# A change to a kernel

A Trainium2 kernel in raw Bass. Each change is traced through the code before it is run; then its result is given, and at the end why.

## The inputs

From the reference program:

~~~python
D_MODEL = 2048
BATCH = 1
SEQ = 512
DEPTH = 1
MEM_LEN = 256
MIX_W = D_MODEL
LRU_W = MIX_W // 4
LRU_BLOCKS = 4
LRU_CONV = 4
LRU_C = 8.0
ML_W = 3 * MIX_W // 8
ML_HEADS = 4
ML_DH = ML_W // ML_HEADS
ML_QKV_BLOCK = 4
ML_CONV = 4
ML_CHUNK = 128
MO_W = MIX_W - LRU_W - ML_W
MO_HEADS = 6
MO_DH = MO_W // MO_HEADS
MOBA_BLOCK = 256
MOBA_TOPK = 3
MOBA_Q_CHUNK = 16
XA_HEADS = 4
XA_DH = 128
XA_W = XA_HEADS * XA_DH
RMS_EPS = 1e-6
LN_EPS = 1e-5
NEG_INF = -1e30
SPLIT_SIZES = (LRU_W, LRU_W, ML_W, ML_W, ML_W, ML_HEADS, ML_HEADS, MO_W, MO_W, MO_W, MO_W)
IN_COLS = sum(SPLIT_SIZES)
SPLIT_POINTS = tuple(int(v) for v in np.cumsum(SPLIT_SIZES)[:-1])
N_MEM = 256
EPS = 1e-6
NEG = -1e30
POOL_WINDOWS = (2, 4, 8, 16)
POOL_GROUPS = 4
POOL_GW = D_MODEL // 8
POOL_W = POOL_GROUPS * POOL_GW
SWA_CONFIGS = ((128, 1), (512, 4), (2048, 16))
SWA_GROUPS = 3
SWA_HPG = 4
SWA_HEADS = SWA_GROUPS * SWA_HPG
HEAD_DIM = 128
SWA_QKV = SWA_HEADS * HEAD_DIM
BLK = 128
GLA_HEADS = 4
def setup_inputs(seed=0):
    out = dict(first_inputs(seed))
    for name, value in second_inputs(seed + 1).items():
        if name != "x":
            out[name + "_2"] = value
    return out
def setup_inputs(seed=0):
    import zlib
    import numpy as np
    out = dict(_drawn_inputs(seed))
    spreads = {}
    factors = {'lru_ba': 8.0,
     'lru_bx': 8.0,
     'ml_conv_b': 3.846,
     'ml_bi': 8.0,
     'ml_norm_g': 5.972,
     'xa_norm_g': 8.0,
     'mem_norm_g': 8.0,
     'g_mem_2': 8.0,
     'pool_scale_2': 21.849,
     'w_alpha_2': 4.757,
     'b_alpha_2': 8.0,
     'g_gla_2': 8.0,
     'w_br_swa_2': 3.183}
    for name, (base, spread) in spreads.items():
        noise = np.random.default_rng([zlib.crc32(name.encode()), seed]).standard_normal(out[name].shape)
        drawn = base * np.exp(spread * noise) if base else spread * noise
        out[name] = jnp.asarray(drawn.astype(out[name].dtype))
    for name, factor in factors.items():
        out[name] = (out[name] * factor).astype(out[name].dtype)
    return out
~~~

## The kernel

This version passes the check below. Parts that the changes do not touch are left out, as marked.

~~~python
from contextlib import ExitStack
import concourse.bass as bass
from concourse import mybir
ALU = mybir.AluOpType
ACT = mybir.ActivationFunctionType
AX = mybir.AxisListType.X
F32 = mybir.dt.float32
F32R = mybir.dt.float32r
U32 = mybir.dt.uint32
P = 128
T = 512
NT = T // P
D = 2048
KT = D // P
# ... lines 15 to 28 left out
MO_HEADS, XA_HEADS, SWA_GROUPS, SWA_HPG, MEM_HEADS = 6, 4, 3, 4, 4
GLA_HEADS, GLA_DK, GLA_DV, GLA_CHUNK = 4, 128, 256, 64
# ... lines 31 to 40 left out
H4, Q2 = {}, {}
_h = _q = 0
for _name, _dh, _dq in PHASES:
    H4[_name], Q2[_name] = _h // RING, _q // 2
# ... lines 45 to 60 left out
CAUSAL = [(0, t + 1) for t in range(NT)]
# ... lines 62 to 66 left out
        self.sem, self.names = sem, names.split()
# ... lines 68 to 72 left out
        self.eng, self.sem, self.base, self.n = eng, sem, 0, 0
# ... lines 74 to 81 left out
        self.before = self.base + self.n
# ... lines 83 to 86 left out
def build(nc, a, out, stop=None):
    with ExitStack() as ctx:
        base = (nc.sbuf_base + 63) // 64 * 64
        place = [base]
        def take(size):
            at = place[0]
            place[0] += (size + 63) // 64 * 64
            return at
        def at(name, shape, offset, dt=F32):
# ... lines 96 to 117 left out
        ht_hi = at("ht_hi", [P, KT, T], ht_hi_at, F32R)
# ... lines 119 to 123 left out
        xy = at("xy", [P, KT, T], xy_at)
# ... lines 125 to 144 left out
        S = [psum(f"s{i}") for i in range(4)]
# ... lines 146 to 150 left out
        hi_done, lo_done, half_done = sem("hi_done"), sem("lo_done"), sem("half_done")
        part_done = sem("part_done")
        bank_free = [sem("bank_free0"), sem("bank_free1")]
        ht_ready, yh_ready = sem("ht_ready"), sem("yh_ready")
# ... lines 155 to 161 left out
        def events(name, names):
            return Events(sem(name), names)
        x_spill = nc.dram_tensor("x_spill", (KT, P, T), F32, kind="Internal").ap()
        x3_spill = nc.dram_tensor("x3_spill", (T, D), F32, kind="Internal").ap()
        def wait(eng, ev, name, task=0):
            eng.wait_ge(ev.sem, ev.value(name, task))
# ... lines 168 to 204 left out
        a_l, a_pt = mo("a_l", [P, 1280]), mo("a_pt", [P, 1280])
        a_o = mo("a_o", [P, T])
# ... lines 207 to 217 left out
        gf_row = at("gf_row", [P, D], m_at)
        lr_at = m_at + 7 * 2048
        lr_raw, lr_w = at("lr_raw", [P, KT, 16], lr_at), at("lr_w", [P, KT * 32 + 96], lr_at + 1024, F32R)
        x3u = at("x3u", [P, NT, T], lr_at + 4096 + 64)
        n_diag = at("n_diag", [P, NT, P], o_at)
        g_vt = at("g_vt", [P, NT, GLA_HEADS * GLA_DV], xy_at)
        gl = Region((kv1_at, kv1_at + 8192), (m_at + 32768, m_end), (xy_at + 16384, xy_at + 32768))
        g_kkt, g_at, g_mask = [gl(f"g_{n}", [P, NT, P]) for n in "kkt at mask".split()]
# ... lines 226 to 229 left out
        g_o = at("g_o", [P, NT, GLA_DV], gl.stretches[2][0])
        g_kt, g_kk, g_x, g_b, g_e, g_y, g_qt = [gl(f"g_{n}", [P, T]) for n in "kt kk x b e y qt".split()]
# ... lines 232 to 236 left out
        yh = at("yh", [P, 8, T], m_at, F32R)
        yl = at("yl", [P, 8, T], m_at + 16384, F32R)
        y_f = at("y_f", [P, 8, T], m_at + 16384)
# ... lines 240 to 247 left out
        p_w = at("p_w", [P, 4, 2, 2, P], kv1_at)
# ... lines 249 to 257 left out
        c_l = at("c_l", [P, 1024], kv1_at)
        c_pt = at("c_pt", [P, 1024], kv1_at + 4096)
        x3t = at("x3t", [P, NT, D], m_at)
        g_row = at("g_row", [P, D], m_at + 32768)
        y_tok = at("y_tok", [P, NT, D], xy_at)
# ... lines 263 to 266 left out
        HT_MEM, HT_X, HT_Y, HT_X1, HT_U, HT_H2, HT_MERGED = range(0, 7 * KT, KT)
        Z_X, Z_X1 = range(0, 2 * KT, KT)
        YH_XA, YH_GLA, YH_SWA, YH_MEM, YH_POOL, YH_END = 0, 4, 12, 16, 20, 28
# ... lines 270 to 277 left out
        att_o, att_ok, att_ot, att_y, att_vt, att_vc = [sem(f"att_{n}") for n in
                                                        "out out_kept out_t y v_t v_copied".split()]
        att_k = sem("att_k")
        norm_sum, norm_root, norm_t, norm_hi = [sem(f"norm_{n}") for n in "sum root t hi".split()]
        norm_sq, norm_acc = sem("norm_sq"), sem("norm_acc")
        pro_pe, pro_act, pro_dve = events("pro_pe", "params"), events("pro_act", "sq root"), \
            events("pro_dve", "params rstd")
# ... lines 285 to 288 left out
        lru_pe, lru_act, lru_dve = events("lru_pe", "gates"), events("lru_act", "z i t root"), \
            events("lru_dve", "xc s y")
        mlg_in, mlg_hi, mlg_ready, mlg_done = [sem(f"mlg_{n}") for n in "in hi ready done".split()]
        mlg_pe, mlg_act, mlg_dve = events("mlg_pe", "gates g sold"), events("mlg_act", "ln rows gc"), \
            events("mlg_dve", "rows sold")
        ml_pe = events("ml_pe", "qk0 v0 qk1 v1 qk2 v2 o0 o1 st0 o2 kt0 num0 st1 cu0 "
                       "kt1 num1 st2 cu1 st3 kt2 num2 cu2 num3 y0 y1 y2")
        ml_act = events("ml_act", "th0 q0 th1 vt0 q1 th2 vt1 q2 o0 vt2 o1 o2 e0 kts0 tot0 z0 e1 "
                        "kts1 tot1 z1 e2 e3 kts2 tot2 z2 tot3 root")
        ml_dve = events("ml_dve", "uc0 k0 v0 uc1 k1 v1 uc2 k2 v2 ot0 ot1 se0 ot2 c0 se1 c1 se2 se3 c2 hn y")
        gla_pe = events("gla_pe", "kk at kv o ot")
# ... lines 300 to 306 stand in the diff
        x3_kept, x3_out, x2_ms, x2_root = [sem(n) for n in "x3_kept x3_out x2_ms x2_root".split()]
        r_diag, r_pe, r_kept = [sem(n) for n in "r_diag r_pe r_kept".split()]
        comb_act = events("comb_act", "z w")
        comb_dve = events("comb_dve", "m")
        mem_act = events("mem_act", "z")
        moz_act = events("moz_act", "z")
        merge_th = [sem("merge_th0"), sem("merge_th1")]
        pool_pe, pool_act, pool_dve = events("pool_pe", "mix"), events("pool_act", "z0 hi0 z1 hi1"), \
            events("pool_dve", "p y0 y1")
        ml_gate, ml_conv, ml_var = events("ml_gate", "rows"), sem("ml_conv"), sem("ml_var")
# ... lines 317 to 319 left out
        gate_rows, gate_sel = xy[:, 9, :], small[:, 40:48]
# ... lines 321 to 339 left out
        def _(sp):
            def half(b, j, src, n=P, ks=8, off=0, s=None):
# ... lines 342 to 344 left out
                dst = raw[:, slot, :].rearrange("p (k n) -> p k n", n=P)[:, off:off + ks, 0:n]
# ... lines 346 to 417 left out
            for kt in range(KT):
                sp.wait_ge(lo_done, th(H4["gv"], kt) - RING)
                sp.dma_start(raw[:, kt % RING, :], w2[kt * P:kt * P + P, C_GV:C_GV + HALF]).then_inc(
# ... lines 421 to 505 left out
        def _(pe):
            def bank_wait(b, q):
                need(pe, bank_free[q % 2], b + q // 2)
            def accumulate(b, j, dst, kts, kk, hi, lo, cols, first, last, fresh=None, done=True, step=1, part=False):
                slot = j % RING
                pe.wait_ge(lo_done, th(b, j))
                for n, kt in enumerate(kts):
                    if fresh is not None:
                        pe.wait_ge(fresh[0], fresh[1] + kt + 1)
# ... lines 515 to 520 left out
                if not part:
                    ins.then_inc(half_done if done else part_done, 1)
# ... lines 523 to 530 left out
            def first_units(b, qb, q, fresh):
                bank_wait(qb, q)
                bank_wait(qb, q + 1)
                for kt in range(KT):
# ... lines 535 to 537 left out
                    pe.wait_ge(ht_ready, fresh + kt + 1)
                    for u in range(2):
                        slot = 2 * u + part
                        wh, wl = [w[:, slot, n * P:(n + 1) * P] for w in (w_hi, w_lo)]
                        for m, (w, x) in enumerate(((wh, ht_hi), (wh, ht_lo), (wl, ht_hi))):
                            ins = pe.matmul(proj[(q + u) % 2][:], w, x[:, kt, :], start=kt == 0 and m == 0,
                                            stop=kt == KT - 1 and m == 2)
                            if (kt, u, m) in ((7, 0, 2), (15, 0, 2), (15, 1, 0), (15, 1, 2)):
                                ins.then_inc(half_done, 1)
# ... lines 547 to 600 left out
            def narrow(dst, w, n, fresh=None):
                for kt in range(KT):
                    if fresh is not None:
                        pe.wait_ge(ht_ready, fresh + kt + 1)
# ... lines 605 to 616 left out
            for pr in range(ML_PAIRS):
# ... lines 618 to 641 left out
                def ml_o(x):
                    wait(pe, ml_act, f"o{x}", pr)
                    wait(pe, ml_act, "vt2", pr)
                    if x:
                        wait(pe, ml_dve, f"ot{x - 1}", pr)
# ... lines 647 to 769 left out
            def out_t(n, o):
                pe.wait_ge(att_ok, n + 2)
                transposes(TB[0], blocks(o)).then_inc(att_ot, 1)
# ... lines 773 to 777 left out
            def moba_head(b, qb, i, before, last=False):
                unit(b, 0, qb, 0)
                if before:
                    out_t(i - 1, a_o)
                else:
                    ml_out(ML_PAIRS - 1)
                unit(b, 2, qb, 1)
                taken(qb, 0)
                v_t((att_y, i + 1), a_v)
                unit(b, 4, qb, 2)
                taken(qb, 1)
                scores(i, a_q, a_k, CAUSAL, i * 3, lambda: taken(qb, 2))
                unit(b, 6, qb, 3)
                if not last:
                    moba_values(i)
            def moba_values(i):
                pe.wait_ge(att_vc, i + 1)
                values(i, a_l, a_pt, tok(a_vt), CAUSAL)
            moba_head(H4["moba"], Q2["moba"], 0, False)
            with pe.Fori(1, MO_HEADS - 1) as i:
                moba_head(i * 2 + H4["moba"], i * 2 + Q2["moba"], i, True)
            n = MO_HEADS - 1
            moba_head(n * 2 + H4["moba"], n * 2 + Q2["moba"], n, True, True)
# ... lines 801 to 810 stand in the diff
                    unit(H4[name], 0, Q2[name], 0, fresh=fresh)
                unit(H4[name], 2, Q2[name], 1)
                with pe.Fori(1, KT // 2) as i:
                    unit(i + H4[name], 0, i + Q2[name], 0)
                    unit(i + H4[name], 2, i + Q2[name], 1)
            wide("wout", None)
# ... lines 817 to 821 left out
            b, qb, wb = H4["xq"], Q2["xq"], H4["xwo"]
# ... lines 823 to 847 left out
            def xwo_part(kt):
                for q in range(2):
                    if kt == 0:
                        bank_wait(Q2["xwo"], q)
                    accumulate(wb, 0, proj[q][:], [kt], q + 2 * kt, o_hi, o_lo, (0, T), kt == 0, kt == 3,
                               (yh_ready, YH_XA), part=kt < 3, done=q == 1)
# ... lines 854 to 856 left out
            pe.wait_ge(att_y, MO_HEADS + 1)
# ... lines 858 to 861 left out
            unit(b, 6, qb, 3, among=lambda: out_t(A_XA, b_o))
            pe.wait_ge(yh_ready, YH_XA + 1)
            xa_values(1)
            xa_scores(2)
            out_t(A_XA + 1, b_o)
            xwo_part(0)
            pe.wait_ge(yh_ready, YH_XA + 2)
            xa_values(2)
            xa_scores(3)
            out_t(A_XA + 2, b_o)
            xwo_part(1)
            pe.wait_ge(yh_ready, YH_XA + 3)
            xa_values(3)
            xwo_part(2)
            out_t(A_XA + 3, b_o)
            xwo_part(3)
            def x2_rows(g):
                pe.wait_ge(bank_free[0], Q2["xwo"] + 2 * g + 2)
                pe.wait_ge(bank_free[1], Q2["xwo"] + 2 * g + 2)
                for t in range(NT):
                    if g:
                        pe.wait_ge(x3_kept, 4 * g - 3 + t)
                    transposes(S[t], [xy[:, 4 * g + n, t * P:(t + 1) * P] for n in range(4)]).then_inc(x2_t, 1)
# ... lines 885 to 890 left out
            def v_rows(blk, t, kts):
                for kt in kts:
                    pe.wait_ge(lo_done, th(H4["gv"], kt))
                    pe.wait_ge(ht_ready, HT_U + kt + 1)
                    wh, wl = [w[:, kt % RING, blk * T:blk * T + T] for w in (w_hi, w_lo)]
                    for m, (x, w) in enumerate(((ht_hi, wh), (ht_lo, wh), (ht_hi, wl))):
                        ins = pe.matmul(VB[blk][t][:], x[:, kt, t * P:(t + 1) * P], w, start=kt == 0 and m == 0,
                                        stop=kt == KT - 1 and m == 2)
                    if blk == 1 and t == NT - 1:
                        ins.then_inc(half_done, 1)
                return ins
            v_rows(0, 0, [0])
            v_rows(0, 1, [0])
            bank_wait(Q2["gv"], 0)
            v_rows(0, 2, [0])
            bank_wait(Q2["gv"], 1)
            v_rows(0, 3, [0])
            x2_rows(3)
            for kt in range(1, 4):
                for t in range(NT):
                    v_rows(0, t, [kt])
            for t in range(2):
                pe.wait_ge(x3_kept, 13 + t)
                v_rows(1, t, range(4))
            pe.wait_ge(x3_kept, 16)
            pe.wait_ge(r_diag, NT)
# ... lines 917 to 925 stand in the diff
                        v_rows(blk, t, [kt])
            for blk in range(2):
                for t in range(NT):
                    ins = v_rows(blk, t, [KT - 2, KT - 1])
# ... lines 930 to 934 left out
            def gla_o(i):
                wait(pe, gla_dve, "st", i)
# ... lines 937 to 948 left out
                ins.then_inc(gla_pe.sem, 1)
            def gla_out(i):
                wait(pe, gla_dve, "o", i)
                for x in range(2):
                    ins = transposes(S[1 + x], [g_o[:, t, x * P:(x + 1) * P] for t in range(NT)])
                ins.then_inc(gla_pe.sem, 1)
            def gla_scores(i):
                wait(pe, gla_dve, "kk", i)
                transposes(TB[0], blocks(g_kk)).then_inc(gla_pe.sem, 1)
# ... lines 958 to 960 left out
                ins.then_inc(gla_pe.sem, 1)
            def gla_states(i):
# ... lines 963 to 968 left out
                ins.then_inc(gla_pe.sem, 1)
# ... lines 970 to 973 left out
            for i in range(GLA_HEADS):
                last = i == GLA_HEADS - 1
# ... lines 976 to 987 left out
                unit(b, 4, qb, 2, among=(lambda: gla_scores(i)) if last else None)
                if last:
# ... lines 990 to 994 left out
                if last:
# ... lines 996 to 998 left out
            def merge(name, yh0, behind=None):
# ... lines 1000 to 1003 left out
                def four(i, begun=True, last=False):
                    b, qb = i * 3 + b0, i * 4 + q0
                    for t in range(4):
                        if t < 3 or not last:
                            unit(b, 2 + 3 * t, qb, 2 * t + 2)
                        if not t and not begun:
                            pe.wait_ge(yh_ready, yh0 + 8)
                        branch(b, 4 + 3 * t if t < 3 or not last else 11, qb, 2 * t + 1)
# ... lines 1012 to 1022 left out
            def swa_head(b, qb, i, before):
                for g in range(SWA_GROUPS + 1):
                    n = i * 3 + A_SWA + g
                    geo = (WINDOW, CAUSAL, CAUSAL)[g % 3]
# ... lines 1027 to 1029 left out
                    if g:
                        pe.wait_ge(att_vc, i * 3 + MO_HEADS + g)
                        values(n - 1, w_l, w_pt, tok(w_vt), (WINDOW, CAUSAL, CAUSAL)[g - 1])
# ... lines 1033 to 1039 left out
                    scores(n, w_q, w_k, geo, i * 9 + 3 * (MO_HEADS + g), lambda: taken(qb, 3 * g + 2))
# ... lines 1041 to 1046 left out
            for i in range(MEM_HEADS):
# ... lines 1048 to 1054 left out
                if i:
                    out_t(i - 1 + A_MEM, c_o)
                taken(qb, 0)
                scores(i + A_MEM, c_q, k2[:, i, :], FULL)
            def merge_sm_four(i, first):
                b, qb = i * 5 + H4["merge_sm"], i * 8 + Q2["merge_sm"]
                for t in range(4):
                    unit(b, 5 * t, qb, 4 * t)
                    if first and t == 0:
                        mem_values(MEM_HEADS - 1)
# ... lines 1065 to 1073 stand in the diff
            with pe.Fori(1, 4) as i:
                merge_sm_four(i, False)
            for g in range(POOL_GROUPS):
# ... lines 1077 to 1079 left out
                if g:
                    wait(pe, pool_dve, "y1", g - 1)
# ... lines 1082 to 1089 left out
            def y2_rows(fb, t, kp):
                j = 8 * fb + kp
                pe.wait_ge(lo_done, th(H4["wout2"], j))
                for kk in range(2):
                    k = 2 * kp + kk
                    wh, wl = [w[:, j % RING, kk * T:kk * T + T] for w in (w_hi, w_lo)]
                    for m, (x, w) in enumerate(((ht_hi, wh), (ht_lo, wh), (ht_hi, wl))):
                        ins = pe.matmul(BANKS[fb % 2][t][:], x[:, k, t * P:(t + 1) * P], w, start=k == 0 and m == 0,
                                        stop=k == KT - 1 and m == 2)
                if t == NT - 1:
                    ins.then_inc(half_done, 1)
# ... lines 1101 to 1118 left out
        def _(act):
            link = Chain(act, act_chain)
            last_half = NH
            def ahead(b, j, halves=2, extra=None):
                for d in range(halves):
                    jj = j + d + 2
                    if isinstance(b, int) and 4 * b + jj >= last_half:
                        return
                    slot = jj % RING
                    act.wait_ge(raw_ready[slot], 16 * (b + jj // RING) + 16)
                    if extra is not None and extra[0] == d:
                        act.wait_ge(mem_half_ready, extra[1])
                    need(act, half_done, th(b, jj) - RING)
                    act.activation(w_hi[:, slot, :], raw[:, slot, :], ACT.Copy).then_inc(hi_done, 1)
            def unit_in(b, j):
                act.wait_ge(half_done, th(b, j))
# ... lines 1135 to 1153 left out
            for k in range(KT):
                act.wait_ge(memt_pe, k + 1)
                link.inc(act.activation(ht_hi[:, k, 0:M], S[k % 4][:, 0:M], ACT.Copy, scale=col("mem_norm_g", k)))
                act.activation(ht_hi[:, k, M:T], S[k % 4][:, M:T], ACT.Copy, scale=col("g_mem", k)).then_inc(memt_hi, 1)
# ... lines 1158 to 1163 left out
            def kv(b, qb, i, ks):
                ahead(b, 0)
                unit_in(b, 1)
                act.activation((k1, k2)[ks][:, i, :], proj[0][:, 0:M], ACT.Copy).then_inc(bank_free[0], 1)
# ... lines 1168 to 1181 left out
            def highs(done, base, among={}):
                act.wait_ge(half_done, done)
                for k in range(KT):
# ... lines 1185 to 1187 left out
                    act.activation(ht_hi[:, k, :], nt["t"][k % 2][:], ACT.Copy).then_inc(norm_hi, 1)
# ... lines 1189 to 1240 left out
            for pr in range(ML_PAIRS):
# ... lines 1242 to 1291 left out
                def ml_exp(c):
                    wait(act, ml_pe, f"st{c}", pr)
# ... lines 1294 to 1300 left out
                def ml_kts(c):
                    wait(act, ml_pe, f"kt{c}", pr)
# ... lines 1303 to 1381 left out
            def exps(n, st, l, geo, masked):
                offs = [sum(g[1] for g in geo[:t]) * P for t in range(NT)]
                for t, (b0, nb) in enumerate(geo):
                    act.wait_ge(att_l, n * 4 + t + 1)
                    lt = l[:, offs[t]:offs[t] + nb * P]
                    act.activation(lt, lt if masked else S[t][:, 0:nb * P], ACT.Exp, bias=st[:, t:t + 1],
                                   accum_out=st[:, 4 + t:5 + t]).then_inc(att_e, 1)
            def copies(n, pt, geo):
                offs = [sum(g[1] for g in geo[:t]) * P for t in range(NT)]
# ... lines 1391 to 1396 stand in the diff
                unit_in(b, 1)
                act.activation(a_v[:], proj[0][:], ACT.Copy).then_inc(bank_free[0], 1)
                ahead(b, 2)
                unit_in(b, 3)
                act.activation(a_q[:], proj[1][:], ACT.Copy, scale=HEAD_SCALE).then_inc(bank_free[1], 1)
                act.wait_ge(att_vt, i + 1)
                act.wait_ge(att_ok, i + 1)
                act.activation(a_vt[:], TB[0][:], ACT.Copy).then_inc(att_vc, 1)
# ... lines 1405 to 1410 stand in the diff
                if not last:
                    copies(i, a_pt, CAUSAL)
            moba_head(H4["moba"], 0, True)
            with act.Fori(1, MO_HEADS - 1) as i:
# ... lines 1415 to 1428 stand in the diff
            def wout_iter(b, qb, i, x_back, begun=False, us=range(2)):
                for u in us:
# ... lines 1431 to 1436 left out
                    squares(xy[:, n, :], n_sq[:], n + Z_X1)
            wout_iter(H4["wout"], Q2["wout"], 0, True, True)
            with act.Fori(1, KT // 2 - 1) as i:
                wout_iter(i + H4["wout"], i + Q2["wout"], i, True)
            def x1_highs(ks):
                for k in ks:
                    act.activation(ht_hi[:, k, :], xy[:, k, :], ACT.Copy, scale=col("xa_norm_g", k)).then_inc(norm_hi, 1)
# ... lines 1444 to 1454 stand in the diff
                act.wait_ge(att_s, 4 * (A_XA + h))
                act.activation(b_q[:], proj[h % 2][:], ACT.Copy, scale=HEAD_SCALE).then_inc(bank_free[h % 2], 1)
# ... lines 1457 to 1469 left out
            ahead(H4["xq"], 2)
# ... lines 1471 to 1475 left out
            ahead(H4["xq"], 4)
# ... lines 1477 to 1479 left out
            ahead(H4["xq"], 6)
# ... lines 1481 to 1504 left out
            for n in range(KT + 1):
# ... lines 1506 to 1520 left out
                if n < KT:
                    act.wait_ge(bank_free[n % 2], Q2["xwo"] + n // 2 + 1)
                    act.activation(ht_hi[:, n, :], xy[:, n, :], ACT.Copy, scale=col("g_pre", n)).then_inc(norm_hi, 1)
# ... lines 1524 to 1544 left out
            for k in range(KT):
# ... lines 1546 to 1549 left out
                act.activation(ht_hi[:, k, :], nt["t"][k % 2][:], ACT.Copy).then_inc(norm_hi, 1)
            v_kept(1)
            act.wait_ge(x3_out, 64)
            def merge(name, branch, parts=("first", "rest")):
                b0, q0 = H4[name], Q2[name]
                def gate(b, j, q, n, t):
                    unit_in(b, j + 1)
# ... lines 1557 to 1560 left out
                def four(i, last=False):
                    b = i * 3 + b0
                    for t in range(4):
                        if t < 3 or not last:
                            ahead(b, 2 + 3 * t, 3)
                            gate(b, 2 + 3 * t, i * 4 + q0 + t, i * 4 + (t + 1), t + 1)
                if "first" in parts:
                    gate(b0, 0, q0, 0, 0)
                if "rest" in parts:
                    with act.Fori(0, 3) as i:
                        four(i)
                    four(3, True)
# ... lines 1573 to 1579 stand in the diff
                act.activation(g_z[:, x, :], proj[x][:], ACT.Tanh, scale=0.5).then_inc(gla_act.sem, 1)
            def gla_root(i):
                wait(act, gla_pe, "o", i)
# ... lines 1583 to 1590 left out
            def gla_kkt(i):
                wait(act, gla_pe, "kk", i)
# ... lines 1593 to 1608 left out
            for i in range(GLA_HEADS):
                last = i == GLA_HEADS - 1
                b = H4["gla"] + 2 * i
                if i:
                    ahead(b, 0)
                    gla_gate(i - 1, 1)
                    unit_in(b, 1)
                    ahead(b, 2)
                    gla_root(i - 1)
                    unit_in(b, 3)
# ... lines 1619 to 1627 stand in the diff
                    gla_gate(i, 0)
                else:
                    gla_gate(i, 0)
# ... lines 1631 to 1633 left out
                if not last:
# ... lines 1635 to 1639 left out
            merge("merge_g", 2, ("first",))
# ... lines 1641 to 1648 left out
            def swa_head(b, i, before):
                for g in range(SWA_GROUPS + 1):
                    n = i * 3 + A_SWA + g
                    geo = (WINDOW, CAUSAL, CAUSAL)
                    u = 3 * g
                    ahead(b, 6 * g)
                    unit_in(b, 6 * g + 1)
                    if g:
                        copies(n - 1, w_pt, geo[g - 1])
                    if g == SWA_GROUPS:
                        break
                    if g == 0:
                        if before:
                            swa_high(i - 1)
                        act.wait_ge(yh_ready, i + YH_SWA)
                    act.activation(w_v[:], proj[u % 2][:], ACT.Copy).then_inc(bank_free[u % 2], 1)
                    ahead(b, 6 * g + 2)
                    unit_in(b, 6 * g + 3)
                    act.activation(w_q[:], proj[(u + 1) % 2][:], ACT.Copy, scale=HEAD_SCALE).then_inc(bank_free[(u + 1) % 2], 1)
                    act.wait_ge(att_vt, i * 3 + MO_HEADS + g + 1)
# ... lines 1669 to 1684 left out
            for i in range(MEM_HEADS):
# ... lines 1686 to 1689 left out
                unit_in(b, 1)
                act.wait_ge(att_s, (i + A_MEM) * 4)
                act.activation(c_q[:], proj[0][:], ACT.Copy, scale=HEAD_SCALE).then_inc(bank_free[0], 1)
                if i:
                    copies(i - 1 + A_MEM, c_pt, FULL)
                ahead(b, 2)
                unit_in(b, 3)
                if i > 1:
                    act.wait_ge(yh_ready, i - 1 + YH_MEM)
# ... lines 1699 to 1701 left out
            def merge_sm_gate(b, qb, i, t, x):
                unit_in(b, 5 * t + 1 + 2 * x)
# ... lines 1704 to 1714 left out
            act.wait_ge(yh_ready, YH_MEM + n)
# ... lines 1716 to 1730 left out
            for g in range(POOL_GROUPS):
                for u in range(4):
# ... lines 1733 to 1738 left out
                    else:
                        x = u - 2
                        if g or x:
                            act.wait_ge(yh_ready, YH_POOL + 2 * g + x)
# ... lines 1743 to 1748 left out
            act.wait_ge(half_done, 4 * H4["wout2"] - 2)
            act.wait_ge(merged_done, 1)
            for k in range(KT):
# ... lines 1752 to 1755 left out
                act.activation(ht_hi[:, k, :], xy[:, k, :], ACT.Copy, scale=0.5).then_inc(norm_hi, 1)
# ... lines 1757 to 1790 left out
        def _(dve):
            link = Chain(dve, dve_chain)
            MUL, ADD, SUB, MAX, MIN = ALU.mult, ALU.add, ALU.subtract, ALU.max, ALU.min
            def unit_in(b, j):
                dve.wait_ge(half_done, th(b, j))
# ... lines 1796 to 1823 left out
            for k in range(KT):
# ... lines 1825 to 1828 left out
                dve.scalar_tensor_tensor(ht_lo[:, k, M:T], S[k % 4][:, M:T], col("g_mem", k),
                                         ht_hi[:, k, M:T].bitcast(F32), MUL, SUB).then_inc(ht_ready, 1)
# ... lines 1831 to 1868 left out
            def low(t, base, ht0, k):
                dve.wait_ge(norm_hi, ht0 - KT + k + 1)
                dve.wait_ge(norm_t, base + k + 1)
                dve.tensor_tensor(ht_lo[:, k, :], t[k % 2][:], ht_hi[:, k, :].bitcast(F32), SUB).then_inc(ht_ready, 1)
# ... lines 1873 to 1897 left out
            def lru_back(qb, i):
# ... lines 1899 to 1910 left out
                dve.scalar_tensor_tensor(xy[:, i, :], l_sz[:], 0.5, l_tr[:], MUL, MUL).then_inc(lru_dve.sem, 1)
# ... lines 1912 to 1947 left out
            for pr in range(ML_PAIRS):
# ... lines 1949 to 2030 left out
                if pr == 0:
# ... lines 2032 to 2044 left out
                    last = r_r[0:4, :].rearrange("p (c n) -> p c n", n=P)[:, :, P - 1]
                    link(dve.tensor_tensor(m_sm[0:4, 8:12], m_sm[0:4, 0:4], last, ADD))
# ... lines 2047 to 2083 left out
                for x in range(3):
                    wait(dve, ml_pe, f"y{x}", pr)
                    t = xy[:, 4 + 3 * pr + x, :]
# ... lines 2087 to 2094 left out
            def logits(n, st, l, geo, strip=None, slope=None, s0=0):
                offs = [sum(g[1] for g in geo[:t]) * P for t in range(NT)]
                for t, (b0, nb) in enumerate(geo):
# ... lines 2098 to 2104 left out
                    dve.tensor_reduce(st[:, t:t + 1], src, AX, MAX, negate=True).then_inc(att_l, 1)
# ... lines 2106 to 2109 left out
            def out_tokens(n, st, o):
                dve.wait_ge(att_o, n + 1)
                link(dve.reciprocal(st[:, 8:12], st[:, 4:8]))
                for t in range(NT):
                    ins = dve.tensor_scalar(o[:, t * P:(t + 1) * P], S[0][:, t * P:(t + 1) * P], st[:, 8 + t:9 + t], None, MUL)
                    if t < NT - 1:
                        link.inc(ins)
                ins.then_inc(att_ok, 1)
            link(dve.tensor_scalar(a_strip[:], dist[:], 0.0, MASKED, ALU.is_gt, MUL))
# ... lines 2119 to 2128 stand in the diff
            def moba_y(i):
                dve.wait_ge(att_ot, i + 1)
# ... lines 2131 to 2141 stand in the diff
                    hi = ht_hi[:, k, :].bitcast(F32)
                    if scale is None:
                        ins = dve.tensor_tensor(ht_lo[:, k, :], x[:, k, :], hi, SUB)
# ... lines 2145 to 2151 stand in the diff
            dve.wait_ge(ht_ready, HT_Y + KT)
            phase_end()
            link(dve.memset(n_acc[:], 0.0))
            def x1_tile(b, i, u):
                n = i * 2 + u
                unit_in(b, 2 * u + 1)
                dve.wait_ge(tile_in[u], i * 16 + 16)
                dve.tensor_tensor(xy[:, n, :], proj[u][:], n_x[u][:], ADD).then_inc(bank_free[u], 1)
# ... lines 2160 to 2163 left out
            def x1_lows(ks):
                for k in ks:
                    dve.wait_ge(norm_hi, HT_X1 - KT + k + 1)
                    dve.scalar_tensor_tensor(ht_lo[:, k, :], xy[:, k, :], col("xa_norm_g", k), ht_hi[:, k, :].bitcast(F32),
                                             MUL, SUB).then_inc(ht_ready, 1)
            with dve.Fori(0, KT // 2 - 1) as i:
                for u in range(2):
                    x1_tile(i + H4["wout"], i, u)
                    x1_sum(i * 2 + u)
# ... lines 2173 to 2182 stand in the diff
                dve.wait_ge(yh_hi, y_from)
                dve.tensor_tensor(lo, y, hi.bitcast(F32), SUB).then_inc(yh_ready, 1)
            def xa_logits(h):
# ... lines 2186 to 2221 left out
            def u_low(k):
                dve.wait_ge(norm_hi, HT_U - KT + k + 1)
                dve.scalar_tensor_tensor(ht_lo[:, k, :], xy[:, k, :], col("g_pre", k), ht_hi[:, k, :].bitcast(F32),
                                         MUL, SUB).then_inc(ht_ready, 1)
            for n in range(KT):
# ... lines 2227 to 2230 left out
                if n % 2:
                    unit_in(H4["xwo"], n // 2)
                else:
                    dve.wait_ge(part_done, n // 2 + 1)
                dve.tensor_tensor(xy[:, n, :], proj[n % 2][:], xy[:, n, :], ADD).then_inc(bank_free[n % 2], 1)
# ... lines 2236 to 2261 left out
            def v_kept(blk):
                for t in range(2, NT):
                    if blk == 1 and t == NT - 1:
                        unit_in(H4["gv"], KT - 1)
# ... lines 2266 to 2271 left out
            for k in range(KT):
                if k == KT - 2:
                    v_kept(0)
                dve.wait_ge(half_done, th(H4["gv"], k))
                if k >= 2:
                    dve.wait_ge(ht_ready, HT_H2 + k - 1)
                dve.scalar_tensor_tensor(t[k % 2][:], xy[:, k, :], col("g_pre", k), n_rstd[:], MUL, MUL).then_inc(norm_t, 1)
# ... lines 2279 to 2288 left out
            def gla_state(i):
                wait(dve, gla_pe, "kv", i)
# ... lines 2291 to 2298 left out
                ins.then_inc(gla_dve.sem, 1)
            def gla_y(i):
# ... lines 2301 to 2303 left out
                for p2 in range(4):
                    o = (S[0], TB[0])[p2 // 2][:, (p2 % 2) * 256:(p2 % 2) * 256 + 256]
                    ins = dve.tensor_scalar(g_o[:, p2, :], o, g_rs[:, p2:p2 + 1], None, MUL)
# ... lines 2307 to 2316 stand in the diff
                    dve.tensor_tensor(yl[:, 2 * i + x, :], y, yh[:, 2 * i + x, :].bitcast(F32), SUB).then_inc(yh_ready, 1)
            def gla_decay(i):
                dve.wait_ge(gla_ln, i + 1)
# ... lines 2320 to 2328 left out
            for i in range(GLA_HEADS):
                last = i == GLA_HEADS - 1
# ... lines 2331 to 2335 left out
                unit_in(b, 1)
                if i:
                    wait(dve, gla_pe, "o", i - 1)
# ... lines 2339 to 2351 stand in the diff
                if last:
                    gla_gate(i, 0)
                else:
                    gla_decay(i + 1)
            n = GLA_HEADS - 1
# ... lines 2357 to 2362 stand in the diff
                taken(qb, 2 * t)
                dst = xy[:, n, :] if first else e_tmp[:]
                dve.scalar_tensor_tensor(dst, e_th[t % 2][:], 1.0, proj[1][:], ADD, MUL).then_inc(bank_free[1], 1)
                if not first:
                    dve.wait_ge(bank_free[1], qb + t + 1)
                    link(dve.tensor_tensor(xy[:, n, :], xy[:, n, :], e_tmp[:], ADD))
# ... lines 2369 to 2391 left out
            geo = (WINDOW, CAUSAL, CAUSAL)
            with dve.Fori(0, SWA_HPG) as i:
                link.enter(i, 38)
                b, qb = i * 5 + H4["swa"], i * 5 + Q2["swa"]
                for g in range(SWA_GROUPS + 1):
# ... lines 2397 to 2403 left out
                    unit_in(b, 6 * g + 5)
# ... lines 2405 to 2445 left out
            dve.wait_ge(yh_ready, YH_SWA + 4)
# ... lines 2447 to 2470 left out
            dve.wait_ge(yh_ready, YH_MEM + 4)
# ... lines 2472 to 2494 left out
            for g in range(POOL_GROUPS):
# ... lines 2496 to 2512 left out
                for x in range(2):
# ... lines 2514 to 2521 left out
                    dve.scalar_tensor_tensor(yl[:, 2 * g + x, :], p_z[:], 0.5, yh[:, 2 * g + x, :].bitcast(F32), MUL, SUB
                                             ).then_inc(yh_ready, 1)
            dve.wait_ge(yh_ready, YH_END)
# ... lines 2525 to 2588 left out
~~~

## The check

Each version is built for the chip and then run in the instruction-level simulator with its race detector on. The run must end, and the outputs must be finite and agree with the reference within bounds. A version can fail by a data race, a semaphore race, a deadlock, NaN or inf, wrong values, a read of memory that it has not written, or a refusal by the build. The simulator fills memory that was never written with NaN and refuses most reads of bytes that still belong to an earlier tile.

## Change 1, to the kernel above

~~~diff
--- before.py
+++ after.py
@@ -300,7 +300,8 @@
         gla_wh, gla_zp, gla_ln, gla_bc, gla_ex = [sem(f"gla_{n}") for n in "wh zp ln bc ex".split()]
         gla_act = events("gla_act", "z0 z1 sq root hi0 hi1")
         gla_kkt_done, gla_qt = sem("gla_kkt_done"), sem("gla_qt")
-        gla_dve = events("gla_dve", "kt kk at st o y0 y1")
+        gla_dve = events("gla_dve", "kt kk at st o")
+        gla_yd = events("gla_yd", "y0 y1")
         lr_in, lr_hi, lr_ready, glr_done, glr_kept = [sem(n) for n in "lr_in lr_hi lr_ready glr_done glr_kept".split()]
         gv_done, gv_act, gv_dve = sem("gv_done"), sem("gv_act"), sem("gv_dve")
         gf_in, x2_t, x2_sq, x2_sq3 = [sem(n) for n in "gf_in x2_t x2_sq x2_sq3".split()]
@@ -801,10 +802,10 @@
             b, f = H4["wout"], (ht_ready, HT_Y)
             bank_wait(Q2["wout"], 0)
             accumulate(b, 0, proj[0][:], range(0, 8), 0, ht_hi, ht_lo, (0, T), True, False, f)
+            moba_values(MO_HEADS - 1)
             accumulate(b, 1, proj[0][:], range(8, 11), 0, ht_hi, ht_lo, (0, T), False, False, f, part=True)
-            moba_values(MO_HEADS - 1)
+            out_t(MO_HEADS - 1, a_o)
             accumulate(b, 1, proj[0][:], range(11, 15), 3, ht_hi, ht_lo, (0, T), False, False, f, part=True)
-            out_t(MO_HEADS - 1, a_o)
             accumulate(b, 1, proj[0][:], range(15, 16), 7, ht_hi, ht_lo, (0, T), False, True, f)
             def wide(name, fresh):
                 if fresh is not None:
@@ -917,9 +918,12 @@
             for t in range(NT):
                 ins = pe.matmul(S[3][:, t * P:(t + 1) * P], ones[:], n_diag[:, t, :], start=True, stop=True)
             ins.then_inc(r_pe, 1)
-            v_rows(1, 2, range(4))
+            v_rows(1, 2, range(2))
             pe.wait_ge(r_kept, 1)
-            v_rows(1, 3, range(4))
+            v_rows(1, 3, range(2))
+            for kt in range(2, 4):
+                for t in range(2, NT):
+                    v_rows(1, t, [kt])
             for kt in range(4, KT - 2):
                 for blk in range(2):
                     for t in range(NT):
@@ -1065,9 +1069,11 @@
                     unit(b, 5 * t + 2, qb, 4 * t + 1)
                     if first and t == 0:
                         out_t(MEM_HEADS - 1 + A_MEM, c_o)
-                        pe.wait_ge(yh_ready, YH_MEM + 4)
+                        pe.wait_ge(yh_ready, YH_MEM + 3)
                     for x in range(2):
                         bank_wait(qb, 4 * t + 2 + x)
+                        if first and t == 0 and x:
+                            pe.wait_ge(yh_ready, YH_MEM + 4)
                         accumulate(b, 5 * t + 4, proj[x][:], range(4 * x, 4 * x + 4), 4 * x, yh, yl, (0, T),
                                    True, True, done=x == 1)
             merge_sm_four(0, True)
@@ -1391,6 +1397,9 @@
                 for t, (b0, nb) in enumerate(geo):
                     act.wait_ge(att_p, n * 4 + t + 1)
                     act.activation(pt[:, offs[t]:offs[t] + nb * P], TB[t % 2][:, 0:nb * P], ACT.Copy).then_inc(att_c, 1)
+            def y_highs(ks):
+                for k in ks:
+                    act.activation(ht_hi[:, k, :], xy[:, k, :], ACT.Copy).then_inc(norm_hi, 1)
             def moba_head(b, i, begun, last=False):
                 if not begun:
                     ahead(b, 0)
@@ -1405,6 +1414,10 @@
                 ahead(b, 4)
                 exps(i, a_st, a_l, CAUSAL, True)
                 ahead(b, 6)
+                if last:
+                    unit_in(b, 6)
+                    y_highs(range(8))
+                    ahead(H4["wout"], 0, 1)
                 unit_in(b, 7)
                 act.wait_ge(att_y, i + 1)
                 act.activation(a_z[:], proj[1][:], ACT.Tanh, scale=0.5).then_inc(moz_act.sem, 1)
@@ -1415,14 +1428,12 @@
                 moba_head(i * 2 + H4["moba"], i, False)
             n = MO_HEADS - 1
             moba_head(n * 2 + H4["moba"], n, False, True)
-            act.wait_ge(half_done, 4 * H4["wout"])
             act.wait_ge(att_y, MO_HEADS)
-            for k in range(KT):
-                if k == KT - 1:
-                    copies(n, a_pt, CAUSAL)
-                    ahead(H4["wout"], 0)
-                    act.wait_ge(att_y, MO_HEADS + 1)
-                act.activation(ht_hi[:, k, :], xy[:, k, :], ACT.Copy).then_inc(norm_hi, 1)
+            y_highs(range(8, KT - 1))
+            copies(n, a_pt, CAUSAL)
+            ahead(H4["wout"], 1, 1)
+            act.wait_ge(att_y, MO_HEADS + 1)
+            y_highs(range(KT - 1, KT))
             phase_end()
             for u in range(2):
                 act.dma_start(n_x[u][:], x_spill[u]).then_inc(tile_in[u], 16)
@@ -1444,11 +1455,14 @@
             i = KT // 2 - 1
             wout_iter(i + H4["wout"], i + Q2["wout"], i, False, us=(0,))
             ahead(i + H4["wout"], 2)
+            unit_in(i + H4["wout"], 2)
+            x1_highs(range(8))
+            ahead(H4["xq"], 0, 1)
             act.wait_ge(bank_free[1], i + Q2["wout"] + 1)
-            x1_highs(range(6))
-            ahead(H4["xq"], 0)
+            x1_highs(range(8, 12))
             squares(xy[:, KT - 1, :], n_sq[:], Z_X1 + KT - 1)
-            x1_highs(range(6, KT))
+            x1_highs(range(12, KT))
+            ahead(H4["xq"], 1, 1)
             nt = {"rstd": n_rstd, "t": [n_t0, n_t1]}
             def xa_query(h):
                 unit_in(H4["xq"], 2 * h + 1)
@@ -1573,7 +1587,7 @@
                     ahead(b0 + 9, 11, 1)
             def gla_highs(i):
                 for x in range(2):
-                    wait(act, gla_dve, f"y{x}", i)
+                    wait(act, gla_yd, f"y{x}", i)
                     act.activation(yh[:, 2 * i + x, :], y_f[:, 2 * i + x, :], ACT.Copy).then_inc(gla_act.sem, 1)
             def gla_gate(i, x):
                 unit_in(H4["gla"] + 2 * i, 5 + 2 * x)
@@ -1619,9 +1633,9 @@
                     ahead(b, 4)
                     gla_highs(i - 1)
                 else:
+                    ahead(b, 2)
                     gla_logs(0)
                     gla_exps(0)
-                    ahead(b, 2)
                     ahead(b, 4)
                 if last:
                     gla_kkt(i)
@@ -2119,10 +2133,11 @@
             link(dve.tensor_tensor(a_strip[:], a_strip[:], dist[:], ADD))
             dve.sem_inc(att_ok, 1)
             dve.sem_inc(att_y, 1)
-            def moba_head(b, i):
+            def moba_logits(b, i):
                 unit_in(b, 5)
                 keys(a_k, proj[0], bank_free[0])
                 logits(i, a_st, a_l, CAUSAL, a_strip, mo_slopes[:, bass.ds(i, 1)])
+            def moba_gate(i):
                 wait(dve, moz_act, "z", i)
                 link(dve.scalar_tensor_tensor(a_z[:], a_z[:], 1.0, proj[1][:], ADD, MUL))
                 dve.sem_inc(bank_free[1], 1)
@@ -2131,11 +2146,12 @@
                 dve.scalar_tensor_tensor(xy[:, i + 10, :], a_z[:], 0.5, TB[0][:], MUL, MUL).then_inc(att_y, 1)
             with dve.Fori(0, MO_HEADS - 1) as i:
                 link.enter(i, 9)
-                moba_head(i * 2 + H4["moba"], i)
+                moba_logits(i * 2 + H4["moba"], i)
+                moba_gate(i)
                 out_tokens(i, a_st, a_o)
                 moba_y(i)
             link.leave(MO_HEADS - 1)
-            moba_head((MO_HEADS - 1) * 2 + H4["moba"], MO_HEADS - 1)
+            moba_logits((MO_HEADS - 1) * 2 + H4["moba"], MO_HEADS - 1)
             def lows(x, ht0, scale, tiles=range(KT)):
                 for k in tiles:
                     dve.wait_ge(norm_hi, ht0 - KT + k + 1)
@@ -2145,7 +2161,9 @@
                     else:
                         ins = dve.scalar_tensor_tensor(ht_lo[:, k, :], x[:, k, :], scale, hi, MUL, SUB)
                     ins.then_inc(ht_ready, 1)
-            lows(xy, HT_Y, None, range(KT - 1))
+            lows(xy, HT_Y, None, range(8))
+            moba_gate(MO_HEADS - 1)
+            lows(xy, HT_Y, None, range(8, KT - 1))
             out_tokens(MO_HEADS - 1, a_st, a_o)
             moba_y(MO_HEADS - 1)
             lows(xy, HT_Y, None, range(KT - 1, KT))
@@ -2173,10 +2191,11 @@
             i = KT // 2 - 1
             x1_tile(i + H4["wout"], i, 0)
             x1_sum(KT - 2)
+            x1_lows(range(8))
             x1_tile(i + H4["wout"], i, 1)
-            x1_lows(range(8))
+            x1_lows(range(8, 12))
             x1_sum(KT - 1)
-            x1_lows(range(8, KT))
+            x1_lows(range(12, KT))
             dve.wait_ge(norm_root, 2)
             link(dve.reciprocal(x_r, x_r))
             def rounded(y, hi, lo, y_from):
@@ -2307,10 +2326,11 @@
                     if p2 < 3:
                         link.inc(ins)
                 ins.then_inc(gla_dve.sem, 1)
+            def gla_tiles(i):
                 wait(dve, gla_pe, "ot", i)
                 for x in range(2):
                     dve.scalar_tensor_tensor(y_f[:, 2 * i + x, :], S[1 + x][:], col("g_gla", 2 * i + x), g_z[:, x, :],
-                                             MUL, MUL).then_inc(gla_dve.sem, 1)
+                                             MUL, MUL).then_inc(gla_yd.sem, 1)
                 for x in range(2):
                     wait(dve, gla_act, f"hi{x}", i)
                     y = y_f[:, 2 * i + x, :]
@@ -2339,13 +2359,19 @@
                 dve.scalar_tensor_tensor(g_qt[:], proj[0][:], GLA_DK ** -0.5, g_e[:], MUL, MUL).then_inc(bank_free[0], 1)
                 if i:
                     gla_y(i - 1)
+                    if last:
+                        wait(dve, gla_pe, "ot", i - 1)
+                    else:
+                        gla_tiles(i - 1)
                 unit_in(b, 3)
                 dve.tensor_tensor(g_kt[:], proj[1][:], g_y[:], MUL).then_inc(gla_dve.sem, 1)
                 link(dve.tensor_tensor(g_kk[:], proj[1][:], g_x[:], MUL))
                 wait(dve, gla_dve, "kt", i)
                 dve.sem_inc(bank_free[1], 1)
                 dve.sem_inc(gla_dve.sem, 1)
-                if not last:
+                if last:
+                    gla_tiles(i - 1)
+                else:
                     gla_gate(i, 0)
                 wait(dve, gla_pe, "at", i)
                 dve.copy_predicated(g_at[:], g_mask[:].bitcast(U32), four(S[0][:])).then_inc(gla_dve.sem, 1)
@@ -2357,6 +2383,7 @@
             gla_state(n)
             gla_gate(n, 1)
             gla_y(n)
+            gla_tiles(n)
             phase_end()
             def merged(n, b, qb, t, first, j=None):
                 unit_in(b, 4 + 3 * t if j is None else j)
~~~

### Trace

1. The diff in order.
 - Events: `y0 y1` leave `gla_dve` for a new `gla_yd`.
 - PE, wout: `moba_values` and `out_t` each move one piece earlier. Banks: proj[0], S, TB.
 - PE, gv: block 1, rows t=2,3 are split at kt 2.
 - PE, merge_sm: the first `yh_ready` wait is +3 for x=0 and +4 for x=1.
 - ACT: `y_highs(range(8))` enters the last moba head; its weight halves are converted one at a time.
 - ACT: `x1_highs` starts after half 2.
 - ACT: `gla_highs` waits on `gla_yd`; `ahead(b, 2)` precedes `gla_logs(0)`.
 - DVE: `moba_head` is split into logits and gate, with 8 lows between; x1 lows are regrouped; `gla_tiles` is split from `gla_y` and comes later for the last head.

2. Early `ht_hi` overwrite, moba to wout. Could PE still read tiles 0..7? `accumulate(b, 0, ..., range(0, 8))` and `accumulate(b, 1, ...)` over 8..15 show that an even half covers tiles 0..7. ACT waits `unit_in(b, 6)` before `y_highs(range(8))`, so only half 7 can be running, on 8..15. Tiles 8..14 follow `unit_in(b, 7)`, the same count as the removed `half_done >= 4*H4["wout"]` (b = H4 moba + 10, two H4 units before wout). DVE writes `ht_lo[k]` only after `norm_hi` for k, which ACT gives after those waits. No read is overwritten.

3. Are xy[0..7] written when ACT reads them without the `att_y` wait? These are lru tiles 0..3 and ml tiles 4..7, written by DVE before the strip instructions. ACT has already met `att_ok` and `att_l` counts from later DVE instructions, and the DVE queue is strict FIFO. Tiles 10..14 still come after `att_y >= 6` (one initial increment plus five heads), and tile 15 after 7. Closed.

4. Weight slots. `ahead` converts jj = j+d+2 once `half_done` reaches `th(b,jj)-RING`. `ahead(wout,0,1)` is jj=2, freed by moba half 6, already awaited. `ahead(wout,1,1)` is jj=3, freed by half 7. Together these are the old `ahead(wout,0)`, in the same order, so the `hi_done` sequence is unchanged.

5. Does the new crossing of three engines lock at head 5?
 - DVE: logits(5) gives `att_l`. ACT: exps, half 6, 8 highs. DVE: 8 lows. ACT: half 7, `att_y >= 6` (head 4, done), tanh. DVE: gate, then lows 8..14 from ACT highs that need nothing more.
 - PE: half 0 of wout needs 8 lows. Then `moba_values(5)` trades `att_p`/`att_c` with ACT `copies`, which follow highs 8..14.
 - PE: tiles 8..10 have lows that DVE does before `out_tokens`. `out_tokens(5)` needs `att_o` 6 and gives `att_ok` 7, which `out_t` wants as n+2 = 7.
 - `out_t` gives `att_ot` 6, `moba_y(5)` gives `att_y` 7, ACT gives high 15, DVE low 15, and PE finishes.
 No cycle. proj[0] stays an open group while values and transposes use S and TB, which are other banks.

6. Does the moved gate break the DVE chain? `moba_head` became logits followed by gate inside the loop, so the nine links per trip stand. At the last head, lows make no chain increment and touch neither `a_z` nor proj[1]. proj[1] is released only after the gate.

7. gv rows. `half_done` rises when blk=1, t=3. New order: t2 k0,1; t3 k0 (inc), k1 (inc); k2 t2, t3 (inc); k3 t2, t3 (inc). Every row has consumed kt before its increment, and the four increments stay in kt order. Bank t=3 still starts after `r_kept >= 1`, and t=2 after `x3_kept >= 16`. The start flag at kt=0 appears once per bank.

8. merge_sm. Does x=0 read a mem tile before head 3 finishes? It reads yh/yl tiles 0..3; x=1 reads 4..7 after YH_MEM+4. The count constants put SWA (12..15) before MEM (16..19), and the phase name orders s then m, which fits SWA on 0..3. The lines that place those tiles are left out, so the layout is supported rather than proved. If SWA holds 0..3, +3 is more than needed. The +4 wait cannot lock: `out_t` for head 3 precedes it, and x=0 needs nothing later.

9. x1 highs. i is the last wout pair, 7. ACT `unit_in(i+wout, 2)` means tiles 0..7 were read by half 2, with only half 3 left on 8..15. xy[0..7] came from pairs 0..3, whose `bank_free` was met by earlier squares. `ahead(xq,0,1)` is jj=2, freed by half 2; jj=3 is freed by half 3, implied by `bank_free[1]` from `x1_tile(...,1)`, which does `unit_in(b, 3)`. DVE order: tile 14, sum, lows 0..7, tile 15, lows 8..11, sum 15, lows 12..15. ACT order: square 14, highs 0..7, highs 8..11, square 15, highs 12..15. Each DVE wait is met by an ACT item that needs no later DVE item. PE needs xq slot 3 only from a conversion that does not wait for xq matmuls.

10. `gla_dve` values with five names. Per head kt, kk, at, then st and o in the next trip before kt: head 0 is 1..3, st is 4, o is 5, and head 1's kt is 6. That agrees with an index plus five per task. `gla_yd` gives 2i+1, 2i+2. ACT awaits it by name, and tiles run in order 0,1,2,3. `gla_tiles(n)` is placed after `gla_y(n)`, before `phase_end`.

11. Last head: kk of head 3 now increments before DVE reads S[1], S[2] of head 2. Could PE overwrite them? `gla_scores(3)` transposes into TB[0], which `gla_y(2)` finished reading before kt, and its scores come back as `four(S[0][:])`. The state matmuls need g_kkt, which ACT writes in `gla_kkt(3)`, after `gla_highs(2)` has waited both `gla_yd` tiles. Those increments complete only after the S[1], S[2] reads. The PE wait line is left out, but the operand itself needs that copy. The retained `wait(dve, gla_pe, "ot", i - 1)` keeps the g_o transposes ahead of the g_kt write.

12. Lock at the last head? DVE tiles(2) wait for hi0 and hi1. ACT reaches `gla_highs(2)` after `unit_in(b, 3)`, which DVE had met too, and only then enters `gla_kkt(3)`. g_z is rewritten by ACT after y1. No cycle.

13. `ahead(b, 2)` at i=0 converts jj 4,5, freed by halves 0,1 of the first unit. It would lock only if that unit waited for `gla_logs`/`gla_exps`. DVE consumes proj[0] with `g_e` after the unit, and the printed PE lines show no such wait; the region at lines 976 to 987 is left out.

14. No fault follows from printed lines. The riskiest new access is the late DVE read of S[1], S[2] at the last GLA head, closed by ACT's `wait(act, gla_yd, ...)` ahead of `gla_kkt`. Residual doubt: the hidden SWA/MEM tile layout and the hidden PE lines at GLA head 0. The forecast is that the check is passed.

Verdict before the run: it passes the check (chance of passing: 84 in 100).

### Result

The version passed the check. It also gave the right result on a Trainium2 chip.

## Why change 1 passed

A near version failed with a data race:

~~~text
RaceCondition: Single-core race (core 0)
WRITE(g_kt_160) without proper synchronization with prior op READ(g_o_159) which is PE instruction #6301, but this WRITE is only synchronized with PE instructions through #6300.
Prior Instruction I-7052 :  PE Matmult wait:S[gla_dve]>=15 out=[dt.float32@s1_set:[[512, 128], [1, 128]]] in=[dt.float32@ident_60_set:[[128, 128], [1, 128]], dt.float32@g_o_159_set:[[1024, 128], [1, 128]]] start_tensor_calc=True stop_tensor_calc=True is_transpose=True tile_size=(128, 128) tile_position=(0, 0) 
[cut]
~~~

From that version to this one:

~~~diff
--- before.py
+++ after.py
@@ -2360,5 +2360,7 @@
                 if i:
                     gla_y(i - 1)
-                    if not last:
+                    if last:
+                        wait(dve, gla_pe, "ot", i - 1)
+                    else:
                         gla_tiles(i - 1)
                 unit_in(b, 3)
~~~

The easiest break was the last GLA head. `gla_tiles` now holds the reads of S[1] and S[2], and for `last` it runs after the g_kt write. Its first line, `wait(dve, gla_pe, "ot", i - 1)`, was also what held that write behind the PE transposes of g_o. The near version wrote `if not last: gla_tiles(i - 1)`, so at i = 3 nothing put the g_kt write behind them.

The message names this pair: the g_kt write against the PE read of g_o at #6301, ordered only through #6300. Its `S[gla_dve]>=15` is the `o` event of head 2 (5·2+5), which is the wait in `gla_out(2)`. So the two tiles share bytes. The code alone shows both coming from Region `gl`, with g_o at `gl.stretches[2][0]`.

The added branch waits on `ot` before `unit_in(b, 3)` and the g_kt write. For i = 1 and 2, `gla_tiles(i - 1)` starts with that wait. The kernel before the change had it inside `gla_y`.

The late S[1]/S[2] reads are likely kept by `gla_yd`: ACT waits for y0 and y1 of head 2 in `gla_highs(2)` before `gla_kkt(3)`. The deciding rule comes from the message and the code: across engines, the later writer must be synchronized through the reader's completion, here by the wait on `ot`.

The trace in hindsight. Step 11 decided it. It says the retained `wait(dve, gla_pe, "ot", i - 1)` keeps the g_o transposes ahead of the g_kt write, which is exactly the pair in the near version's message. Its event counts in step 10 recount correctly: five names per head, so `o` of head 2 is 15. Step 14 ranked the late S[1]/S[2] read as riskiest; the near run shows the g_kt write was the one that broke.

Step 8 guessed the SWA/MEM tile layout from left-out lines, step 11 argued without the PE wait line, which is not printed, and step 13 rested on the PE lines of GLA head 0. The pass shows that no fault arose from these in the run, without printing the lines.

To carry over. When a helper that begins with a semaphore wait is split off or moved later, check each write left ahead of it against the reads that the wait protected, including tiles under other names that share the same bytes.
